# A change to a kernel

A Trainium2 kernel in raw Bass. Each change is traced through the code before it is run; then its result is given, and at the end why.

## The inputs

From the reference program:

~~~python
D_MODEL = 2048
BATCH = 1
SEQ = 256
DEPTH = 2
CHUNK = 64
NORM_EPS = 1e-6
MLSTM_HEADS = 4
MLSTM_DQK = 128
MLSTM_DV = 256
GATE_SOFTCAP = 15.0
RET_HEADS = 4
RET_DK = 256
RET_DV = 256
ROPE_BASE = 10000.0
GDN_QK_HEADS = 16
GDN_V_HEADS = 32
GDN_DK = 128
GDN_DV = 128
CONV_WIDTH = 4
D_FF = -(-8 * D_MODEL // (3 * 256)) * 256
MLSTM_QK_W = MLSTM_HEADS * MLSTM_DQK
MLSTM_V_W = MLSTM_HEADS * MLSTM_DV
RET_QK_W = RET_HEADS * RET_DK
RET_V_W = RET_HEADS * RET_DV
L0_SPLITS = [MLSTM_QK_W, MLSTM_QK_W, MLSTM_V_W, MLSTM_V_W, 2 * MLSTM_HEADS,
             RET_QK_W, RET_QK_W, RET_V_W, RET_V_W]
L0_IN_W = sum(L0_SPLITS)
L0_MIX_W = MLSTM_V_W + RET_V_W
GDN_QK_W = GDN_QK_HEADS * GDN_DK
GDN_V_W = GDN_V_HEADS * GDN_DV
GDN_CONV_C = 2 * GDN_QK_W + GDN_V_W
L1_SPLITS = [GDN_CONV_C, GDN_V_W, GDN_V_HEADS, GDN_V_HEADS]
L1_IN_W = sum(L1_SPLITS)
kernel_name = 'hybrid_mlstm_retention_gdn_trunk'
_drawn_inputs = setup_inputs
def setup_inputs(seed: int = 0) -> dict:
    key = jax.random.key(seed)
    ks = jax.random.split(key, 32)
    f32 = jnp.float32
    def dense(k, fan_in, fan_out):
        return jax.random.normal(k, (fan_in, fan_out), f32) * (fan_in ** -0.5)
    def gain(k, n):
        return 1.0 + 0.02 * jax.random.normal(k, (n,), f32)
    x = jax.random.normal(ks[0], (BATCH, SEQ, D_MODEL), f32)
    positions = jnp.broadcast_to(jnp.arange(SEQ, dtype=jnp.int32)[None, :], (BATCH, SEQ))
    i_bias = 0.1 * jax.random.normal(ks[1], (MLSTM_HEADS,), f32)
    f_bias = jnp.linspace(3.0, 6.0, MLSTM_HEADS, dtype=f32) + 0.1 * jax.random.normal(ks[2], (MLSTM_HEADS,), f32)
    dt = jnp.exp(jax.random.uniform(ks[3], (GDN_V_HEADS,), f32, minval=math.log(1e-3), maxval=math.log(1e-1)))
    return {
        'x': x,
        'positions': positions,
        'l0_norm_mix': gain(ks[4], D_MODEL),
        'l0_w_in': dense(ks[5], D_MODEL, L0_IN_W),
        'l0_gate_bias': jnp.concatenate([i_bias, f_bias]),
        'l0_mlstm_norm': gain(ks[6], MLSTM_V_W),
        'l0_w_out': dense(ks[7], L0_MIX_W, D_MODEL),
        'l0_norm_ffn': gain(ks[8], D_MODEL),
        'l0_w_gate': dense(ks[9], D_MODEL, D_FF),
        'l0_w_up': dense(ks[10], D_MODEL, D_FF),
        'l0_w_down': dense(ks[11], D_FF, D_MODEL),
        'l1_norm_mix': gain(ks[12], D_MODEL),
        'l1_w_in': dense(ks[13], D_MODEL, L1_IN_W),
        'l1_conv_w': jax.random.normal(ks[14], (CONV_WIDTH, GDN_CONV_C), f32) * (CONV_WIDTH ** -0.5),
        'l1_a_log': jnp.log(jax.random.uniform(ks[15], (GDN_V_HEADS,), f32, minval=1.0, maxval=16.0)),
        'l1_dt_bias': dt + jnp.log(-jnp.expm1(-dt)),
        'l1_gdn_norm': gain(ks[16], GDN_DV),
        'l1_w_out': dense(ks[17], GDN_V_W, D_MODEL),
        'l1_norm_ffn': gain(ks[18], D_MODEL),
        'l1_w_gate': dense(ks[19], D_MODEL, D_FF),
        'l1_w_up': dense(ks[20], D_MODEL, D_FF),
        'l1_w_down': dense(ks[21], D_FF, D_MODEL),
        'final_norm': gain(ks[22], D_MODEL),
    }
def setup_inputs(seed=0):
    import zlib
    import numpy as np
    out = dict(_drawn_inputs(seed))
    spreads = {}
    factors = {'l0_mlstm_norm': 6.029,
     'l0_norm_ffn': 3.506,
     'l1_norm_mix': 3.893,
     'l1_gdn_norm': 6.219,
     'l1_norm_ffn': 14.561,
     'final_norm': 8.017}
    for name, (base, spread) in spreads.items():
        noise = np.random.default_rng([zlib.crc32(name.encode()), seed]).standard_normal(out[name].shape)
        drawn = base * np.exp(spread * noise) if base else spread * noise
        out[name] = __import__('jax').numpy.asarray(drawn.astype(out[name].dtype))
    for name, factor in factors.items():
        out[name] = (out[name] * factor).astype(out[name].dtype)
    return out
~~~

## The kernel

This version passes the check below. Parts that the changes do not touch are left out, as marked.

~~~python
from contextlib import ExitStack
import numpy as np
import concourse.bass as bass
from concourse import mybir
F32 = mybir.dt.float32
F32R = mybir.dt.float32r
I32 = mybir.dt.int32
ALU = mybir.AluOpType
ACT = mybir.ActivationFunctionType
AX = mybir.AxisListType
P = 128
SEQ, D = 256, 2048
M = SEQ // P
KT = D // P
FF = -(-8 * D // (3 * 256)) * 256
FKT = FF // P
NB = 512
EPS = 1e-6
SLOTS = 4
MH, MDQK, MDV = 4, 128, 256
RH, RD = 4, 256
QKH, VH, GD = 16, 32, 128
CW = 4
ROUNDS = 4
LEAF = 32
HQ, HV = QKH // ROUNDS, VH // ROUNDS
# ... lines 27 to 36 left out
HALF = P // 2
# ... lines 38 to 40 left out
CONST_AT = {}
# ... lines 42 to 46 left out
def shape_constants():
    a, b = np.arange(P)[:, None], np.arange(P)[None, :]
    c = np.zeros((P, CONST_W), np.float32)
    def put(name, v):
        lo, hi = CONST_AT[name]
# ... lines 52 to 60 left out
    i, half = np.arange(LEAF)[None, :, None], np.arange(LEAF // 2)[None, None, :]
# ... lines 62 to 75 left out
UNIT0, BLOCK0, UPB = {}, {}, {}
# ... lines 77 to 81 left out
UNIT_END, BLOCK_END = _u, _b
# ... lines 83 to 125 left out
def build(nc, A, out):
    with ExitStack() as ctx:
        def sb(name, shape, dt=F32):
            return ctx.enter_context(nc.sbuf_tensor(name, shape, dt))
        def sem(name):
            return ctx.enter_context(nc.semaphore(name))
# ... lines 132 to 134 left out
        whi = sb("whi", [P, SLOTS, 2 * NB], F32R)
        wlo = sb("wlo", [P, SLOTS, 2 * NB], F32R)
        x = sb("x", [P, M, D])
        xs = sb("xs", [P, M, NB])
# ... lines 139 to 143 left out
        ssq = sb("ssq", [P, M, 4])
        mean = sb("mean", [P, M])
        rms = sb("rms", [P, M])
        rstd = sb("rstd", [P, M])
        epsc = sb("epsc", [P, 2])
# ... lines 149 to 195 left out
        A_ = at(64 * KB, [P, M, HV, P])
# ... lines 197 to 222 left out
        fgain = nc.alloc_sbuf_tensor_at("fgain", [P, D], F32, offset=hT_at)
        assert arena_end <= nc.sbuf_usable_end, (arena_end, nc.sbuf_usable_end)
        acc = [ctx.enter_context(nc.psum_tensor(f"acc{i}", [P, M, NB], F32)) for i in range(2)]
        aux = [ctx.enter_context(nc.psum_tensor(f"aux{i}", [P, 2 * NB], F32)) for i in range(2)]
# ... lines 227 to 229 left out
        raw_in = [sem(f"raw_in{i}") for i in range(SLOTS)]
        hi_done = sem("hi_done")
        lo_done = sem("lo_done")
        unit_used = sem("unit_used")
        acc_read = [sem(f"acc_read{i}") for i in range(2)]
# ... lines 235 to 238 left out
        xs_copied = sem("xs_copied")
        xt_ready = sem("xt_ready")
        xhi_done = sem("xhi_done")
        first_sq = sem("first_sq")
        first_hi = sem("first_hi")
        xlo_done = sem("xlo_done")
# ... lines 245 to 289 left out
        end_dve = sem("end_dve")
        o_sq = sem("o_sq")
        o_mean = sem("o_mean")
        o_root = sem("o_root")
        o_normed = sem("o_normed")
        o_stored = sem("o_stored")
        o_loaded = [sem(f"o_loaded{r}") for r in range(ROUNDS - 1)]
        gated = sem("gated")
# ... lines 298 to 304 stand in the diff
        def col_block(w, col):
            return w.rearrange("(k p) n -> p k n", p=P)[:, :, bass.ds(col, NB)]
        NORM_OF = {"out0": 1, "dn0": 2, "out1": 3, "dn1": 4}
        def l0_slots(mixer, w, slots=L0_SLOTS):
            if w in slots:
                next(mixer)
        def rounds(gdn, u):
            for r in range(ROUNDS):
                if FIRST_SLOT <= u - ROUND_AT[r] < ROUND_SLOTS:
                    gdn(r, u - ROUND_AT[r])
        tokens = lambda c: slice(c * P, (c + 1) * P)
        head = lambda h: slice(h * P, (h + 1) * P)
        flat = lambda t: t.rearrange("p a b -> p (a b)")
        quarter = lambda b: slice(b * LEAF, (b + 1) * LEAF)
        small = lambda slot, a, n: gate_t[:, slot, a:a + n]
        of_round = lambda slot, r, c: gate_t[:, slot, 32 * c + HV * r:32 * c + HV * r + HV]
# ... lines 321 to 324 left out
        def _(sp):
            def unit(w, u, j, col):
                sp.wait_ge(lo_done, u - (SLOTS - 1))
                sp.dma_start(wraw[:, j % SLOTS, :].rearrange("p (k n) -> p k n", k=2),
                             col_block(w, col)[:, 2 * j:2 * j + 2, :]).then_inc(raw_in[j % SLOTS], 16)
            def first_unit(w, col, j):
                sp.dma_start(wraw[:, j, :].rearrange("p (k n) -> p k n", k=2),
                             col_block(w, col)[:, 2 * j:2 * j + 2, :]).then_inc(raw_in[j], 16)
            def phase(name, n_body, lo, hi, cols, tiles=range(64)):
                upb = UPB[name]
                with sp.Fori(lo, hi) as i:
                    for b, (wt, col) in enumerate(cols(i)):
                        for j in range(upb):
                            u = UNIT0[name] + (i * n_body + b) * upb + j
                            sp.wait_ge(lo_done, u - (SLOTS - 1))
# ... lines 340 to 345 left out
            sp.dma_start(const[:, 0:P], A["shape_constants"][:, 0:P]).then_inc(first_in, 16)
            sp.dma_start(gains[:], A["gains"].rearrange("p (n k) -> p n k", n=4)).then_inc(first_in, 16)
# ... lines 348 to 361 left out
            sp.dma_start(const[:, P:], A["shape_constants"][:, P:]).then_inc(consts_in, 16)
# ... lines 363 to 366 left out
            sp.dma_start(mnorm[:], A["l0_mlstm_norm"].rearrange("(a n) -> a n", a=1).to_broadcast([P, MH * MDV])
                         ).then_inc(consts_in, 16)
            gate_columns(w0, L0_GATES, 0)
            for j in range(6, 2 * UPB["l0a"]):
                unit(w0, j, j % UPB["l0a"], L0_COLS[j // UPB["l0a"]])
            phase("l0a", 2, 1, 2, lambda i: [(w0, i * 2 * NB + L0_COLS[b]) for b in range(2)])
            phase("l0b", 2, 0, 1, lambda i: [(w0, i * 2 * NB + L0_COLS[4 + b]) for b in range(2)])
            for n in range(4):
                for b in range(2):
                    for j in range(UPB["l0c"]):
                        unit(w0, UNIT0["l0c"] + (2 * n + b) * UPB["l0c"] + j, j, L0_COLS[6 + 2 * n + b])
# ... lines 378 to 382 left out
            for b, col in enumerate(l1_cols):
                if b == 1:
                    sp.wait_ge(unit_used, UNIT0["l1"])
                    gate_columns(w1, L1_GATES, 1)
                    sp.dma_start(gnorm[:], A["l1_gdn_norm"].rearrange("(n a) -> n a", a=1)).then_inc(l1_const, 16)
                    sp.dma_start(conv_w[:], A["conv"].rearrange("p (c w) -> p c w", w=CW)).then_inc(l1_const, 16)
                    for n, g in enumerate(("l1_a_log", "l1_dt_bias")):
                        sp.dma_start(gate_t[:, 8, 32 * n:32 * n + 32], A[g].rearrange("(a n) -> a n", a=1).to_broadcast([P, 32])
                                     ).then_inc(l1_const, 16)
                for j in range(UPB["l1"]):
                    unit(w1, UNIT0["l1"] + b * UPB["l1"] + j, j, col)
            phase("out1", 2, 0, 2, lambda i: [(A["l1_w_out"], i * 2 * NB + b * NB) for b in range(2)], OUT1_W)
            phase("gu1", 2, 0, FF // NB, lambda i: [(A["l1_w_gate"], i * NB), (A["l1_w_up"], i * NB)])
            down1 = lambda i: [(A["l1_w_down"], i * 2 * NB + b * NB) for b in range(2)]
            phase("dn1", 2, 0, 1, down1)
            sp.wait_ge(unit_used, UNIT0["dn1"])
# ... lines 399 to 410 stand in the diff
                with pool.Fori(0, 2) as i:
                    for b in range(2):
                        pool.wait_ge(acc_read[b], i + (BLOCK0[name] // 2 + 1))
                        nc.gpsimd.tensor_copy(x[:, :, bass.ds(i * 2 * NB + b * NB, NB)], xs[:]).then_inc(xs_copied, 1)
            def sums_of(r, c):
                at = VH * c + HV * r
                return sums_dram[at:at + HV, :].rearrange("(a h) n -> a (h n)", a=1).to_broadcast([P, HV * P])
            def decay_rows(r):
                for c in range(M):
                    pool.dma_start(EA[:, c].rearrange("p h n -> p (h n)"), sums_of(r, c)).then_inc(ea_loaded, 16)
                for c in range(M):
                    pool.wait_ge(ea_loaded, 16 * D_AT(r, M - 1))
                    nc.gpsimd.tensor_tensor(EA[:, c], C["neg"][:, 0:P].unsqueeze(1).to_broadcast([P, HV, P]), EA[:, c], ALU.subtract
                                            ).then_inc(ea_masked, 1)
            def decay_columns(r):
# ... lines 426 to 429 left out
                for c in range(M):
                    pool.wait_ge(et_loaded, 16 * D_AT(r, M - 1))
                    nc.gpsimd.tensor_tensor(ET[:, c], C["neg_t"].unsqueeze(1).to_broadcast([P, HV, P]), ET[:, c], ALU.add
# ... lines 433 to 465 left out
            for n in range(3):
                pool.wait_ge(acc_read[n % 2], BLOCK0["dn1"] // 2 + n // 2 + 1)
                nc.gpsimd.tensor_copy(x[:, :, n * NB:(n + 1) * NB], xs[:]).then_inc(xs_copied, 1)
        @block.tensor
        def _(pe):
            def hi_products(pair, k, hi, lo, slot, kk, first):
                wh = whi[:, slot, kk * NB:(kk + 1) * NB]
                for m in range(M):
                    tok = slice(m * P, (m + 1) * P)
                    nc.tensor.matmul(pair[m], hi[:, k, tok], wh, start=first, stop=False)
                    nc.tensor.matmul(pair[m], lo[:, k, tok], wh, start=False, stop=False)
            def lo_products(pair, k, k_last, hi, slot, kk):
                wl = wlo[:, slot, kk * NB:(kk + 1) * NB]
                for m in range(M):
                    mm = nc.tensor.matmul(pair[m], hi[:, k, m * P:(m + 1) * P], wl, start=False, stop=k_last)
                return mm
            def gemm_block(name, base_u, base_b, hi, lo, slot0, parity, midway=None, fresh=False, between=None, tiles=range(64)):
                upb = UPB[name]
                if not fresh:
                    pe.wait_ge(acc_read[parity], base_b)
                for j in range(upb):
                    pair = [acc[parity][:, m, :] for m in range(M)]
                    slot = (slot0 + j) % SLOTS
                    pe.wait_ge(hi_done, base_u + (j + 1))
                    for kk in range(2):
                        hi_products(pair, tiles[2 * j] + kk, hi, lo, slot, kk, j == 0 and kk == 0)
                    pe.wait_ge(lo_done, base_u + (j + 1))
                    for kk in range(2):
                        mm = lo_products(pair, tiles[2 * j] + kk, 2 * j + kk == 2 * upb - 1, hi, slot, kk)
                    mm.then_inc(unit_used, 1)
                    if j == 3 and midway is not None:
# ... lines 497 to 502 stand in the diff
                o = aux4[2][0:w, 0:SEQ]
                for k in range(KT):
                    w_hi, w_lo = (g[layer][:, k * w:(k + 1) * w] for g in (gw_hi, gw_lo))
                    nc.tensor.matmul(o, w_hi, hT_hi[:, k, :], start=k == 0, stop=False)
                    nc.tensor.matmul(o, w_lo, hT_hi[:, k, :], start=False, stop=False)
                    mm = nc.tensor.matmul(o, w_hi, hT_lo[:, k, :], start=False, stop=k == KT - 1)
                mm.then_inc(gw_used, 1)
            def gate_transposes(layer):
                pe.wait_ge(gates_out, layer + 1)
                w = GW[layer]
                for m in range(M):
                    mm = nc.tensor.transpose(aux4[2 + m][:, 0:w], gates_T[layer][0:w, m * P:(m + 1) * P], ident[0:w, 0:w])
                mm.then_inc(gates_tr, 1)
            def transposes(src, dst, n):
                for t in range(n):
                    for m in range(M):
                        mm = nc.tensor.transpose(dst[:, t * SEQ + m * P:t * SEQ + (m + 1) * P],
                                                 src(m, t), ident)
                return mm
            def body(name, i, n_body, hi, lo, midways, fresh=(), between=None, tiles=range(64)):
                for b in range(n_body):
                    upb = UPB[name]
                    gemm_block(name, i * (n_body * upb) + (UNIT0[name] + b * upb),
                               i * (n_body // 2) + (BLOCK0[name] + b) // 2, hi, lo, b * upb, b % 2,
                               midways[b], b in fresh, between, tiles)
            xs_tile = lambda m, t: xs[:, m, t * P:(t + 1) * P]
            prod_tile = lambda m, t: prod[:, m, t * P:(t + 1) * P]
            def residual_phase(name, hi, lo, transposed, tiles=range(64), last_f=None, between=None):
                done = 4 * (NORM_OF[name] - 1)
                def xt(i, b):
                    def f():
                        pe.wait_ge(acc_read[1 - b], i + (BLOCK0[name] // 2 + b))
                        pe.wait_ge(xlo_done, i * 2 + (done + b + 3))
# ... lines 536 to 545 stand in the diff
                        pe.wait_ge(acc_read[1], BLOCK0[name] // 2 + 2)
                        transposes(xs_tile, aux[0], 4).then_inc(xt_ready, 1)
                    if w == 5:
                        pe.wait_ge(xlo_done, 4 * (NORM_OF[name] + 1))
                return between
            def ffn(name, after, n0):
                def tr(i):
                    def f():
                        pe.wait_ge(acc_read[1], i + BLOCK0[name] // 2)
# ... lines 555 to 558 left out
                body(name, 0, 2, hT_hi, hT_lo, [None, None], between=last_x_block(after))
                body(name, 1, 2, hT_hi, hT_lo, [tr(1), None])
                with pe.Fori(2, FF // NB) as i:
                    body(name, i, 2, hT_hi, hT_lo, [tr(i), None])
# ... lines 563 to 565 left out
            def projected(blocks):
                for b in range(2):
                    pe.wait_ge(acc_read[b], blocks // 2)
            def l0_mixer():
                pe.wait_ge(consts_in, 16 * 4)
                for i in range(2 * M):
                    yield
                    l0(f"rot{i}_mul")
                    for t in range(2 * RH):
                        mm = nc.tensor.transpose(aux[i % 2][:, t * P:(t + 1) * P], rot[:, t // 2, t % 2, :], ident)
                    mm.then_inc(l0_step, 1)
# ... lines 577 to 580 left out
                for dst, col in ((aux[0], QM), (aux[1], KM)):
                    mm = transposes(lambda m, t: pr[:, m, col + t * P:col + (t + 1) * P], dst, MH)
                mm.then_inc(l0_step, 1)
                for h in range(RH):
# ... lines 585 to 589 left out
                    for d in range(2):
                        mm = nc.tensor.matmul(aux4[0][:, SEQ:3 * P], krT[:, 2 * h + d, P:], qrT[:, 2 * h + d, P:],
                                              start=d == 0, stop=d == 1)
                    mm.then_inc(l0_step, 1)
# ... lines 594 to 608 left out
                for h in range(MH):
# ... lines 610 to 616 left out
                    for i in range(3):
                        mm = nc.tensor.transpose(aux4[0][:, i * P:(i + 1) * P], d_sb[:, i * P:(i + 1) * P], ident)
                    mm.then_inc(l0_step, 1)
# ... lines 620 to 645 left out
                nc.tensor.matmul(aux4[3][:, 0:64], C["after"], la, start=True, stop=True).then_inc(gate_step, 1)
            def gdn(r, s):
                def conv_transposes(b, to):
                    pe.wait_ge(acc_read[b % 2], (BLOCK0["l1"] + 4 * r + b) // 2 + 1)
                    transposes(lambda m, t: qkv[:, m, b * NB + t * P:b * NB + (t + 1) * P], to, 4).then_inc(conv_tr, 1)
                def token_major(b, to):
                    pe.wait_ge(conv_silu, TOK_AT(r, b))
                    for m in range(M):
                        for t in range(4):
                            mm = nc.tensor.transpose(to[:, m * NB + t * P:m * NB + (t + 1) * P],
                                                     conv_out[b][:, t, tokens(m)], ident)
                    mm.then_inc(tok_tr, 1)
                def products(first, to):
                    for c in range(M):
                        for h in range(HQ):
                            mm = nc.tensor.matmul(to[:, head(HQ * c + h)], qkT[:, 4 + h, tokens(c)], qkT[:, first + h, tokens(c)],
                                                  start=True, stop=True)
                    mm.then_inc(gram, 1)
                def per_head(to, left, right):
                    for h in range(HV):
                        mm = nc.tensor.matmul(to[:, head(h)], left(h), right(h), start=True, stop=True)
                    return mm
                def quarters(to, left, right):
                    for h in range(HV):
                        mm = nc.tensor.matmul(to[0:HALF, h * HALF:(h + 1) * HALF], left(h), right(h), start=True, stop=True)
                    mm.then_inc(lev_psum, 1)
                def level_q(c, to):
                    for h in range(HV):
                        for b in (0, 2):
                            mm = nc.tensor.matmul(to[quarter(b), h * LEAF:(h + 1) * LEAF], A_[quarter(b + 1), c, h, quarter(b)],
                                                  TT[quarter(b + 1), c, h, quarter(b + 1)], start=True, stop=True)
                    mm.then_inc(lev_psum, 1)
                def level_t(c, to):
                    for h in range(HV):
# ... lines 680 to 682 left out
                        mm = nc.tensor.matmul(to[quarter(1), h * LEAF:(h + 1) * LEAF], Q32[quarter(0), c, h, :],
                                              T[quarter(0), c, h, quarter(0)], start=True, stop=True)
                    mm.then_inc(lev_psum, 1)
# ... lines 686 to 713 left out
                if s == 24:
                    pe.wait_ge(gram_mask, GRAM_AT(r, "kk"))
# ... lines 716 to 766 left out
            def first_transposes(n):
                pe.wait_ge(x_in[n], 16)
                if n >= 2:
                    pe.wait_ge(xlo_done, n - 1)
                transposes(lambda m, t: x[:, m, n * NB + t * P:n * NB + (t + 1) * P], first_xt[n], 4).then_inc(xt_ready, 1)
            def first_blocks(w):
                if w in (0, 2):
                    first_transposes(2 + w // 2)
                if w in (1, 3, 5):
                    pe.wait_ge(xlo_done, (w + 3) // 2)
            first_transposes(0)
            first_transposes(1)
            pe.wait_ge(xlo_done, 1)
# ... lines 780 to 787 left out
            body("l0c", 0, 8, hT_hi, hT_lo, [None] * 8, between=lambda w: l0_slots(mixer, w + 16))
# ... lines 789 to 793 left out
            residual_phase("out0", mixT_hi, mixT_lo, True, between=last_heads)
            last_f = ffn("gu0", "out0", 0)
            residual_phase("dn0", fT_hi, fT_lo, True, last_f=last_f[0], between=last_f[1])
            last_x = last_x_block("dn0")
# ... lines 798 to 804 left out
            def between_l1(w):
# ... lines 806 to 808 left out
                if w == GATES_AT + 4:
                    gate_transposes(1)
                if w == GATES_AT + 10:
                    gdn_gates()
                rounds(gdn, w)
                if w in O_SLOTS:
                    if w == O_SLOTS[0]:
                        pe.wait_ge(o_normed, ROUNDS)
# ... lines 817 to 823 stand in the diff
            residual_phase("out1", oT_hi, oT_lo, True, OUT1_O, between=last_round)
            last_f = ffn("gu1", "out1", FF // NB)
            residual_phase("dn1", fT_hi, fT_lo, False, last_f=last_f[0], between=last_f[1])
        @block.scalar
        def _(act):
            def body(name, i, n_body, hook):
                upb = UPB[name]
                for b in range(n_body):
                    for j in range(upb):
                        w = b * upb + j
                        s = w % SLOTS
                        act.wait_ge(raw_in[s], i * (n_body * upb // SLOTS * 16) + 16 * ((UNIT0[name] + w) // SLOTS + 1))
                        if not (isinstance(i, int) and i * n_body * upb + UNIT0[name] + w < SLOTS):
                            act.wait_ge(unit_used, i * (n_body * upb) + (UNIT0[name] + w - SLOTS + 1))
                        nc.scalar.activation(whi[:, s, :], wraw[:, s, :], ACT.Copy).then_inc(hi_done, 1)
                        hook(i, b, j)
            def gate_hi(layer):
                act.wait_ge(gw_in, 16 * (layer + 1))
                nc.scalar.activation(gw_hi[layer][:], gw_raw[layer][:], ACT.Copy).then_inc(gw_hi_done, 1)
            def gates_copy(layer):
                act.wait_ge(gw_used, layer + 1)
                w = GW[layer]
                nc.scalar.activation(gates_T[layer][0:w, :], aux4[2][0:w, 0:SEQ], ACT.Copy).then_inc(gates_out, 1)
            def copy_out(name, n, parity, dst, func=ACT.Copy):
                act.wait_ge(unit_used, n * UPB[name] + (UNIT0[name] + UPB[name]))
                for m in range(M):
                    a = nc.scalar.activation(dst(m), acc[parity][:, m, :], func, scale=rstd[:, m:m + 1])
                return a.then_inc(acc_read[parity], 1)
            def root(norm):
                act.wait_ge(mean_done, norm + 1)
                nc.scalar.activation(rms[:], mean[:], ACT.Sqrt, bias=epsc[:, 0:1], scale=1.0 / D).then_inc(rms_done, 1)
                act.wait_ge(rstd_done, norm + 1)
            def squares_of(n, src):
                for m in range(M):
                    a = nc.scalar.activation(aux[1][:, m * NB:(m + 1) * NB], src(m), ACT.Square,
                                             accum_out=ssq[:, m, bass.ds(n, 1)])
                return a
            def x_hi(norm, n, xt):
                act.wait_ge(xt_ready, n + (4 * norm + 1))
                for t in range(4):
                    a = nc.scalar.activation(hT_hi[:, bass.ds(n * 4 + t, 1), :].rearrange("p a b -> p (a b)"),
                                             xt[:, t * SEQ:(t + 1) * SEQ], ACT.Copy,
                                             scale=gains[:, norm, bass.ds(n * 4 + t, 1)])
                return a
            def x_block(norm, n, src):
# ... lines 869 to 871 left out
                a.then_inc(xhi_done, 1)
            def residual_phase(name, first_block=lambda j: None):
                norm = NORM_OF[name]
                def hook(i, b, j):
                    if isinstance(i, int) and i == 0 and b == 0:
                        first_block(j)
                    if j == 7 and not (b == 0 and isinstance(i, int) and i == 0):
                        n = i * 2 + (b - 1)
                        act.drain()
                        act.wait_ge(acc_read[1 - b], i + (BLOCK0[name] // 2 + b))
                        x_block(norm, n, lambda m: xs[:, m, :])
                body(name, 0, 2, hook)
                with act.Fori(1, 2) as i:
                    body(name, i, 2, hook)
            def last_x_block(name):
                act.drain()
                act.wait_ge(acc_read[1], BLOCK0[name] // 2 + 2)
                x_block(NORM_OF[name], 3, lambda m: xs[:, m, :])
            def ffn(name, after, n0):
# ... lines 891 to 894 left out
                def hook(i, b, j):
# ... lines 896 to 900 left out
                    if b == 1 and j == 3:
                        if not (first and n0 == 0):
                            act.wait_ge(acc_read[1], i + BLOCK0[name] // 2)
# ... lines 904 to 920 left out
            def done(a):
# ... lines 922 to 1029 left out
            last_f = ffn("gu0", "out0", 0)
# ... lines 1031 to 1044 left out
            def gdn(r, s):
                def tap(b):
                    act.wait_ge(conv_tr, TOK_AT(r, b))
                    for t in range(4):
                        w = conv_tile(r, b) + t
                        a = nc.scalar.activation(conv_out[b][:, t, :], conv_psum[b][:, t * SEQ:(t + 1) * SEQ], ACT.Copy,
                                                 scale=conv_w[:, w, CW - 1:CW])
# ... lines 1052 to 1060 left out
                def output_squares(c):
                    for h in range(HV):
                        a = nc.scalar.activation(flat(k_tok[:])[:, head(h)], o_r[:, c, head(h)], ACT.Square,
                                                 accum_out=small(6, HV * c + h, 1))
# ... lines 1065 to 1075 left out
                def value_rows(b):
                    act.wait_ge(tok_tr, TOK_AT(r, b))
                    for c in range(M):
                        for h in range(4):
                            n = HV * c + 4 * (b == V1) + h
                            a = nc.scalar.activation(v_tok[int(b == V1)][:, c, h, :], aux[0][:, c * NB + h * P:c * NB + (h + 1) * P], ACT.Copy,
                                                     scale=small(3, n, 1))
                    a.then_inc(tok_copy, 1)
                def level_copy(step, dst, rows, cols):
                    for c in range(M):
                        act.wait_ge(lev_psum, LEVEL_PSUM(r, f"{step}_{c}"))
# ... lines 1087 to 1103 left out
                if s == 6:
                    nc.scalar.activation(small(2, 8, 8), small(2, 0, 8), ACT.Sqrt, bias=epsc[:, 0:1], scale=1.0).then_inc(root_set, 1)
# ... lines 1106 to 1135 left out
                if s == 27:
                    nc.scalar.activation(small(2, 32, 8), small(2, 24, 8), ACT.Sqrt, bias=epsc[:, 1:2], scale=float(GD)).then_inc(root_set, 1)
# ... lines 1138 to 1150 left out
                if s == 33:
                    act.wait_ge(end_psum, END_PSUM(r, "vn0"))
                    nc.scalar.activation(o_r[:, 0, :], aux[0][:, :], ACT.Copy).then_inc(end_act, 1)
                if s == 34:
                    if not r:
                        act.wait_ge(xs_copied, 8)
                    act.wait_ge(end_psum, END_PSUM(r, "s"))
                    nc.scalar.activation(flat(St), aux[0][:, :], ACT.Copy).then_inc(end_act, 1)
                if s == 36:
# ... lines 1160 to 1164 left out
                    nc.scalar.activation(o_r[:, 1, :], aux[0][:, :], ACT.Copy).then_inc(end_act, 1)
# ... lines 1166 to 1172 left out
                if s == 41:
                    act.wait_ge(o_mean, r + 1)
                    nc.scalar.activation(small(6, 16, 16), small(6, 16, 16), ACT.Sqrt, bias=epsc[:, 0:1], scale=1.0 / GD).then_inc(o_root, 1)
# ... lines 1176 to 1188 left out
            def o_split(n):
                act.wait_ge(o_tr, 2 * n + 2)
                for g in range(2):
                    t = O_AT[O_ORDER[n]] * HV + 4 * g
                    nc.scalar.activation(oT_hi[:, t:t + 4, :].rearrange("p a b -> p (a b)"), aux[g][:, :], ACT.Copy, scale=gnorm[:, 0:1]
                                         ).then_inc(o_hi, 1)
            def hook_l1(i, b, j):
                w = b * UPB["l1"] + j
                if w == 3:
                    last_x_block("dn0")
                if w == 4:
                    root(2)
# ... lines 1201 to 1212 left out
                    o_split(O_SLOTS.index(w - AHEAD))
            body("l1", 0, 24, hook_l1)
            def last_round(j):
                if j == 3:
                    z_out(7)
                if j == 7:
                    o_split(3)
            residual_phase("out1", last_round)
# ... lines 1221 to 1232 stand in the diff
            def body(name, i, n_body, hook):
                upb = UPB[name]
                for b in range(n_body):
                    for j in range(upb):
                        w = b * upb + j
                        s = w % SLOTS
                        dve.wait_ge(hi_done, i * (n_body * upb) + (UNIT0[name] + w + 1))
                        if not (isinstance(i, int) and i * n_body * upb + UNIT0[name] + w < SLOTS):
                            dve.wait_ge(unit_used, i * (n_body * upb) + (UNIT0[name] + w - SLOTS + 1))
                        V.tensor_tensor(wlo[:, s, :], wraw[:, s, :], whi[:, s, :].bitcast(F32), ALU.subtract).then_inc(lo_done, 1)
                        hook(i, b, j)
# ... lines 1244 to 1247 left out
            def recip(norm):
                dve.wait_ge(rms_done, norm + 1)
                V.reciprocal(rstd[:], rms[:]).then_inc(rstd_done, 1)
                dve.drain()
            def x_lo(norm, n):
                dve.wait_ge(xhi_done, n + (4 * norm + 1))
                xt = aux[0] if norm else first_xt[n]
                if norm < 4:
# ... lines 1256 to 1261 left out
                    a.then_inc(xlo_done, 1)
            def mean_square():
                V.tensor_reduce(mean[:], ssq[:], AX.X, ALU.add).then_inc(mean_done, 1)
            def residual_phase(name, first_block=lambda j: None):
                norm = NORM_OF[name]
                def add(n, parity):
                    dve.wait_ge(unit_used, n * UPB[name] + (UNIT0[name] + UPB[name]))
                    if not (norm == 1 and isinstance(n, int) and n == 0):
                        dve.wait_ge(xs_copied, n + 4 * (norm - 1))
                    dve.wait_ge(xhi_done, n + 4 * norm)
                    V.tensor_tensor(xs[:], acc[parity][:, :, :], x[:, :, bass.ds(n * NB, NB)], ALU.add
                                    ).then_inc(acc_read[parity], 1)
                def x_gain(n):
                    dve.wait_ge(consts_in, 16 * 5)
                    dve.wait_ge(xs_copied, n + 13)
                    part = x[:, :, bass.ds(n * NB, NB)]
                    V.tensor_tensor(part, part, fgain[:, bass.ds(n * NB, NB)].unsqueeze(1).to_broadcast([P, M, NB]), ALU.mult
                                    ).then_inc(x_gained, 1)
                def hook(i, b, j):
                    if b == 0 and isinstance(i, int) and i == 0:
                        first_block(j)
                        return
                    if j == 3:
                        add(i * 2 + (b - 1), (b + 1) % 2)
                    if j == 7:
                        x_lo(norm, i * 2 + (b - 1))
                    if norm == 4 and not (isinstance(i, int) and i == 0):
                        if j == 9:
                            x_gain(i * 2 + (b - 2))
                        if b == 1 and j == 12:
                            x_gain(i * 2)
                body(name, 0, 2, hook)
                with dve.Fori(1, 2) as i:
                    body(name, i, 2, hook)
                def last_x_block(j):
                    if j == 1:
                        add(3, 1)
                    if j == 3:
                        x_lo(norm, 3)
                        mean_square()
                    if j == 4:
                        recip(norm)
                return last_x_block
            def ffn(name, after, last_x_block, n0):
                norm = NORM_OF[after]
                def up(i):
                    dve.wait_ge(acc_read[0], i + BLOCK0[name] // 2)
                    dve.wait_ge(unit_used, i * (2 * UPB[name]) + UNIT0[name])
                    if isinstance(i, int) and i == 1:
                        dve.wait_ge(xs_copied, 4 * norm)
# ... lines 1312 to 1316 left out
                    a.then_inc(acc_read[1], 1)
# ... lines 1318 to 1335 left out
                def last_f(j):
# ... lines 1337 to 1361 left out
            V.memset(epsc[:, 1:2], GD * EPS).then_inc(eps_set, 1)
# ... lines 1363 to 1367 left out
            a.then_inc(xlo_done, 1)
# ... lines 1369 to 1373 left out
            def done(a):
# ... lines 1375 to 1397 left out
                V.tensor_scalar(d_rows[:, 0, :], C["after"], lf[0], None, ALU.mult)
                V.tensor_scalar(d_rows[:, 1, :], C["ones"], lf[1], None, ALU.mult)
                V.tensor_scalar(d_rows[:, 2, :], C["after"], lf[1], None, ALU.mult)
# ... lines 1401 to 1550 left out
            last_x_block = residual_phase("out0", last_heads)
            last_f = ffn("gu0", "out0", last_x_block, 0)
            last_x_block = residual_phase("dn0", last_f)
            def gdn_gates():
                dve.wait_ge(l1_const, 16 * 4)
                dve.wait_ge(gates_tr, 2)
                for m in range(M):
                    mm = slice(32 * m, 32 * m + 32)
# ... lines 1559 to 1569 left out
                for m in range(M):
                    mm = slice(32 * m, 32 * m + 32)
# ... lines 1572 to 1578 left out
            def gdn(r, s):
# ... lines 1580 to 1689 left out
                if s == 36:
                    dve.wait_ge(end_psum, END_PSUM(r, "o1"))
                    V.tensor_tensor(o_r[:, 1, :], aux[1][:, :], flat(qs[:]), ALU.add).then_inc(end_dve, 1)
# ... lines 1693 to 1701 left out
                if s == 42:
# ... lines 1703 to 1708 left out
                    V.tensor_tensor(o, o, small(6, 48, 16).unsqueeze(2).to_broadcast([P, M * HV, GD]), ALU.mult).then_inc(o_normed, 1)
            def gate(n):
# ... lines 1711 to 1714 left out
                dve.wait_ge(acc_read[n % 2], (BLOCK0["l1"] + Z_BLOCK) // 2 + n // 2 + 1)
# ... lines 1716 to 1724 left out
            def hook_l1(i, b, j):
                w = b * UPB["l1"] + j
                if b == 0:
                    last_x_block(j)
                if w == GATES_AT:
                    gate_lo(1)
                if w in (GATES_AT + 6, GATES_AT + 8, GATES_AT + 13):
                    next(gates, None)
                if w in Z_GATED:
                    gate(Z_GATED.index(w))
                rounds(gdn, w - AHEAD)
                if w - AHEAD in O_SLOTS:
                    o_split(O_SLOTS.index(w - AHEAD))
            body("l1", 0, 24, hook_l1)
# ... lines 1739 to 1757 stand in the diff
def layout(inputs):
    arrays = {f"in_{name}": np.ascontiguousarray(inputs[name]) for name in WEIGHTS}
    gains = [np.asarray(inputs[n]).reshape(KT, P).T for n in ("l0_norm_mix", "l0_norm_ffn", "l1_norm_mix", "l1_norm_ffn")]
    arrays["in_gains"] = np.ascontiguousarray(np.concatenate(gains, 1))
    conv = np.asarray(inputs["l1_conv_w"]).reshape(CW, -1, P)
    arrays["in_conv"] = np.ascontiguousarray(conv.transpose(2, 1, 0).reshape(P, -1))
    arrays["in_positions"] = np.ascontiguousarray(np.asarray(inputs["positions"]).reshape(M, P).T)
    arrays["in_shape_constants"] = shape_constants()
    return arrays
def kernel(**inputs):
# ... lines 1768 to 1773 left out
    out = nc.dram_tensor("out_y", (SEQ, D), F32, kind="ExternalOutput").ap()
    build(nc, aps, out)
    r = run_bass_kernel_spmd(nc, [arrays], core_ids=[0])
    return r.results[0]["out_y"].reshape(1, SEQ, D)
~~~

## The check

Each version is built for the chip and then run in the instruction-level simulator with its race detector on. The run must end, and the outputs must be finite and agree with the reference within bounds. A version can fail by a data race, a semaphore race, a deadlock, NaN or inf, wrong values, a read of memory that it has not written, or a refusal by the build. The simulator fills memory that was never written with NaN and refuses most reads of bytes that still belong to an earlier tile.

## Change 1, to the kernel above

~~~diff
--- before.py
+++ after.py
@@ -298,7 +298,13 @@
         o_tr = sem("o_tr")
         o_hi = sem("o_hi")
         o_lo = sem("o_lo")
-        epi_step = [sem(f"epi_step{m}") for m in range(M)]
+        half_done = sem("half_done")
+        last_added = sem("last_added")
+        last_squares = sem("last_squares")
+        last_mean = sem("last_mean")
+        last_rms = sem("last_rms")
+        last_rstd = sem("last_rstd")
+        epi_step = [[sem(f"epi_step{m}_{n}") for n in range(4)] for m in range(M)]
         l1_const = sem("l1_const")
         x_gained = sem("x_gained")
         out_done = sem("out_done")
@@ -399,12 +405,11 @@
             sp.dma_start(fgain[:], A["final_norm"].rearrange("(a n) -> a n", a=1).to_broadcast([P, D])
                          ).then_inc(consts_in, 16)
             phase("dn1", 2, 1, 2, down1)
-            half = lambda n: slice(n * D // 2, (n + 1) * D // 2)
-            for n in range(2):
-                for m in range(M):
-                    sp.wait_ge(epi_step[m], n + 1)
-                    sp.dma_start(out[m * P:(m + 1) * P, half(n)], x[:, m, half(n)]).then_inc(out_done, 16)
-            sp.wait_ge(out_done, 16 * 2 * M)
+            for m in range(M):
+                for n in (1, 0, 2, 3):
+                    sp.wait_ge(epi_step[m][n], 1)
+                    sp.dma_start(out[m * P:(m + 1) * P, n * NB:(n + 1) * NB], x[:, m, n * NB:(n + 1) * NB]).then_inc(out_done, 16)
+            sp.wait_ge(out_done, 16 * 4 * M)
         @block.gpsimd
         def _(pool):
             def keep_x(name):
@@ -497,6 +502,34 @@
                         midway()
                     if between is not None:
                         between(slot0 + j)
+            def last_gemm_block(name, hi, lo):
+                upb = UPB[name]
+                base_u, base_b = UNIT_END - upb, BLOCK_END // 2 - 1
+                units_done = lambda j: (base_u + j + 1, (base_u + j) % SLOTS)
+                pe.wait_ge(acc_read[1], base_b)
+                for j in range(upb - SLOTS):
+                    n, slot = units_done(j)
+                    pe.wait_ge(hi_done, n)
+                    for kk in range(2):
+                        hi_products([acc[1][:, m, :] for m in range(M)], 2 * j + kk, hi, lo, slot, kk, j == 0 and kk == 0)
+                    pe.wait_ge(lo_done, n)
+                    for kk in range(2):
+                        mm = lo_products([acc[1][:, m, :] for m in range(M)], 2 * j + kk, False, hi, slot, kk)
+                    mm.then_inc(unit_used, 1)
+                for m in range(M):
+                    tok = slice(m * P, (m + 1) * P)
+                    for j in range(upb - SLOTS, upb):
+                        n, slot = units_done(j)
+                        pe.wait_ge(hi_done, n)
+                        for kk in range(2):
+                            wh = whi[:, slot, kk * NB:(kk + 1) * NB]
+                            nc.tensor.matmul(acc[1][:, m, :], hi[:, 2 * j + kk, tok], wh, start=False, stop=False)
+                            nc.tensor.matmul(acc[1][:, m, :], lo[:, 2 * j + kk, tok], wh, start=False, stop=False)
+                        pe.wait_ge(lo_done, n)
+                        for kk in range(2):
+                            mm = nc.tensor.matmul(acc[1][:, m, :], hi[:, 2 * j + kk, tok], wlo[:, slot, kk * NB:(kk + 1) * NB],
+                                                  start=False, stop=j == upb - 1 and kk == 1)
+                    mm.then_inc(half_done, 1)
             def gate_products(layer):
                 pe.wait_ge(gw_lo_done, layer + 1)
                 w = GW[layer]
@@ -536,10 +569,13 @@
                         transposes(xs_tile, aux[0], 4).then_inc(xt_ready, 1)
                     return f if transposed else None
                 body(name, 0, 2, hi, lo, [last_f, xt(0, 1)], between=between, tiles=tiles)
+                if not transposed:
+                    body(name, 1, 1, hi, lo, [None])
+                    last_gemm_block(name, hi, lo)
+                    return
                 with pe.Fori(1, 2) as i:
                     body(name, i, 2, hi, lo, [xt(i, 0), xt(i, 1)], tiles=tiles)
-                if transposed:
-                    pe.wait_ge(xlo_done, done + 4 + 3)
+                pe.wait_ge(xlo_done, done + 4 + 3)
             def last_x_block(name):
                 def between(w):
                     if w == 1:
@@ -817,7 +853,7 @@
                     o_transposes(O_SLOTS.index(w))
             body("l1", 0, 24, hT_hi, hT_lo, [None] * 24, between=between_l1)
             def last_round(w):
-                if w == 7:
+                if w == 4:
                     o_transposes(3)
                 if w == 11:
                     pe.wait_ge(o_lo, 8)
@@ -1221,12 +1257,16 @@
             last_f = ffn("gu1", "out1", FF // NB)
             residual_phase("dn1", last_f)
             nc.scalar.activation(gate_t[:, 9, 0:1], epsc[:, 0:1], ACT.Sqrt)
-            last_x_block("dn1")
-            root(4)
-            act.wait_ge(x_gained, 4)
-            for n in range(2):
-                nc.scalar.activation(x[:, 1, n * D // 2:(n + 1) * D // 2], x[:, 1, n * D // 2:(n + 1) * D // 2], ACT.Copy, scale=rstd[:, 1:2]
-                                     ).then_inc(epi_step[1], 1)
+            act.drain()
+            act.wait_ge(x_gained, 1)
+            for m in range(M):
+                act.wait_ge(last_added, m + 1)
+                nc.scalar.activation(aux[1][:, m * NB:(m + 1) * NB], xs[:, m, :], ACT.Square, accum_out=ssq[:, m, 3:4]
+                                     ).then_inc(last_squares, 1)
+                act.wait_ge(last_mean, m + 1)
+                nc.scalar.activation(rms[:, m:m + 1], mean[:, m:m + 1], ACT.Sqrt, bias=epsc[:, 0:1], scale=1.0 / D).then_inc(last_rms, 1)
+                act.wait_ge(last_rstd, m + 1)
+                nc.scalar.activation(x[:, m, 0:NB], x[:, m, 0:NB], ACT.Copy, scale=rstd[:, m:m + 1]).then_inc(epi_step[m][0], 1)
         @block.vector
         def _(dve):
             V = nc.vector
@@ -1739,19 +1779,26 @@
             def last_round(j):
                 if j == 5:
                     gate(7)
-                if j == 9:
+                if j == 8:
                     o_split(3)
             last_x_block = residual_phase("out1", last_round)
             last_f = ffn("gu1", "out1", last_x_block, FF // NB)
-            last_x_block = residual_phase("dn1", last_f)
-            last_x_block(1)
-            dve.drain()
-            V.tensor_tensor(x[:, :, 3 * NB:], xs[:], fgain[:, 3 * NB:].unsqueeze(1).to_broadcast([P, M, NB]), ALU.mult).then_inc(x_gained, 1)
-            last_x_block(3)
-            last_x_block(4)
-            for n in range(2):
-                V.tensor_scalar(x[:, 0, n * D // 2:(n + 1) * D // 2], x[:, 0, n * D // 2:(n + 1) * D // 2], rstd[:, 0:1], None, ALU.mult
-                                ).then_inc(epi_step[0], 1)
+            residual_phase("dn1", last_f)
+            dve.wait_ge(xs_copied, 3 + 4 * 3)
+            dve.wait_ge(xhi_done, 3 + 4 * 4)
+            for m in range(M):
+                dve.wait_ge(half_done, m + 1)
+                V.tensor_tensor(xs[:, m, :], acc[1][:, m, :], x[:, m, 3 * NB:], ALU.add).then_inc(last_added, 1)
+                dve.drain()
+                V.tensor_tensor(x[:, m, 3 * NB:], xs[:, m, :], fgain[:, 3 * NB:], ALU.mult)
+                dve.wait_ge(last_squares, m + 1)
+                V.tensor_reduce(mean[:, m:m + 1], ssq[:, m, :], AX.X, ALU.add).then_inc(last_mean, 1)
+                dve.wait_ge(last_rms, m + 1)
+                V.reciprocal(rstd[:, m:m + 1], rms[:, m:m + 1]).then_inc(last_rstd, 1)
+                dve.drain()
+                for n in range(1, 4):
+                    V.tensor_scalar(x[:, m, n * NB:(n + 1) * NB], x[:, m, n * NB:(n + 1) * NB], rstd[:, m:m + 1], None, ALU.mult
+                                    ).then_inc(epi_step[m][n], 1)
 WEIGHTS = ["x", "l0_w_in", "l0_gate_bias", "l0_mlstm_norm", "l0_w_out", "l0_w_gate", "l0_w_up", "l0_w_down",
            "l1_w_in", "l1_a_log", "l1_dt_bias", "l1_gdn_norm", "l1_w_out", "l1_w_gate", "l1_w_up", "l1_w_down",
            "final_norm"]
~~~

### Trace

1. The diff, hunk by hunk.
 - Semaphores: six new single ones. `epi_step` becomes M lists of four.
 - SP: eight stores of one token tile by NB columns, each after its own `epi_step[m][n]`, and a final `out_done` wait of 16·8.
 - PE, new `last_gemm_block`: touches `acc[1]`, `whi`, `wlo`, `hi_done`, `lo_done`, `unit_used`, `half_done`.
 - PE, `residual_phase`: for `dn1` (transposed False) the trip `Fori(1, 2)` is replaced by `body(name, 1, 1, hi, lo, [None])` plus `last_gemm_block`, then a return.
 - PE, `last_round`: `o_transposes(3)` moves from w 7 to w 4.
 - ACT tail: per-m square, root and scaling of columns 0:NB. Touches `xs`, `aux[1]`, `ssq`, `rms`, `x`.
 - DVE: `o_split(3)` moves from j 9 to 8. The tail becomes a per-m chain over `xs`, `acc[1]`, `x`, `mean`, `rstd`.

2. Shapes first. FF = 22·256 = 5632, so FKT = 44 and a `dn1` block has 22 units of two k-tiles. Four blocks give 88 units, and `dn1` is the last phase (`UNIT_END` is used as its end). Write U for `UNIT0["dn1"]` and B for `BLOCK0["dn1"]`. Blocks 0 and 1 are trip 0; blocks 2 and 3 are trip 1. Block 2 therefore owns units U+44 to U+65, block 3 units U+66 to U+87.

3. Does `last_gemm_block` index its units rightly? `base_u = UNIT_END - upb` = U+66, and `base_b = BLOCK_END // 2 - 1` = (B+4)//2 − 1 = B//2 + 1. The former trip gave `i * (n_body * upb) + (UNIT0[name] + b * upb)` = 44 + U + 22 = U+66, and `1 + (B+1)//2`, the same for even B. The slot is (U+66+j) % 4. ACT and DVE use w % 4 with w = 22+j; with U a multiple of 4, which the `raw_in` count `(UNIT0[name] + w) // SLOTS + 1` presumes, both are (2+j) % 4. Slots agree.

4. Do the last four units, which no longer increment `unit_used`, starve a waiter? The largest wait in the ACT and DVE `body` loops is 44 + U + 43 − 4 + 1 = U+84. The 18 early units bring the count to U+66+18 = U+84, if the earlier blocks count fully. The old `add(3, 1)`, which wanted U+88, is gone. SP paces on `lo_done`. No starvation.

5. The remaining call is `body(name, 1, 1, hi, lo, [None])`. What does `body` pass for block 2? It executes
 `gemm_block(name, i * (n_body * upb) + (UNIT0[name] + b * upb), i * (n_body // 2) + (BLOCK0[name] + b) // 2, ...)`.
 With i = 1, n_body = 1, b = 0: the base unit is 1·(1·22) + U = U+22, and the block base is 1·0 + B//2 = B//2. Block 2 needs U+44 and B//2 + 1. The factor n_body multiplies the trip index, and halving n_body makes trip 1 count as one block, so the waits are those of block 1 or earlier.

6. Consequence on the slots. In block 2, j = 0 uses slot 0 (slot0 = 0), physically right for unit U+44. Its wait is `pe.wait_ge(hi_done, U+23)`; at j = 10, `hi_done` ≥ U+33; at j = 21, `hi_done` ≥ U+44. Block 1, just before on PE, already waited `hi_done` ≥ U+44 and `lo_done` ≥ U+44 at its last unit. So every wait of block 2, hi and lo, holds before it is reached.

7. Is there another line that orders block 2's reads behind ACT's and DVE's writes? ACT writes unit U+44 into `whi[:, 0, :]` after `unit_used` ≥ 44+U−4+1 = U+41, and signals `hi_done` U+45, which PE no longer asks for. DVE's `wlo` likewise signals `lo_done` U+45. The midway argument is `[None]`, `between` is not passed, and `acc_read[0]` ≥ B//2 is an old count. The next PE wait on these counters is in `last_gemm_block`, `hi_done` ≥ U+67, after block 2. Nothing orders PE's read of `whi` slot 0 for unit U+44 against ACT's write of it, and the same for slots 1 to 3 and for `wlo`. PE can even run through all 22 units, increment `unit_used` for them, and let ACT refill slots in any relation to the reads.

8. Is it instead a hang? `unit_used` still rises by 22 in block 2, only early. ACT's and DVE's waits are lower bounds, so they pass sooner. `lo_done` advances and SP goes on; `last_gemm_block` waits U+67 and gets it. No cycle appears. The values could also be wrong, if stale weights of units U+40 to U+43 still sit in the slots, but the unordered overlap comes before any output comparison.

9. Also `acc[0]`: block 2's first matmul needs block 0's `add(0, 0)` to have read it. DVE issues that at j = 3 of block 1, ahead of later lo units which PE did wait on in block 1, so DVE's queue order probably covers this part.

10. Is the moved `o_transposes(3)` at w 4 a cycle? DVE's `gate(7)` sits after unit 5's lo, ACT's `z_out(7)` after j 3. DVE's unit 5 needs `unit_used` of unit 1, already given before PE stops after unit 4. ACT's `o_split(3)` at j 7 and DVE's at 8 keep the order hi, then lo. The body of `o_transposes` is left out.

11. Tail, PSUM: `acc[1][:, 0]` and `acc[1][:, 1]` are 2 KiB each, separate banks, so DVE reading m = 0 after `half_done` 1 while PE writes m = 1 does not meet it. ACT's `aux[1]` halves are its own.

12. Tail, SBUF: DVE overwrites `xs` after `xs_copied` 15 (12 + 3 copies) and `xhi_done` 19, which covers ACT's read of block 2. ACT reads `xs[:, m, :]` after `last_added`, DVE reduces after `last_squares`, and `rms` and `rstd` hand over by their semaphores. ACT scales `x[:, m, 0:NB]` after `x_gained` ≥ 1, the increment of `x_gain(0)`; DVE handles columns NB onwards itself with a drain after `rstd`. Each store waits for its own semaphore. This closes.

13. Weighing: the chain of the tail holds, but block 2 of `dn1` runs on waits already satisfied, on every schedule, so PE's reads of `whi` and `wlo` are unordered with the ACT and DVE writes. The race detector should report that before wrong values would be compared. Forecast: a data race.

Verdict before the run: it fails with a data race (chance of passing: 3 in 100).

### Result

The version failed with a data race.

~~~text
RaceCondition: Single-core race (core 0)
READ(whi) without proper synchronization with prior op WRITE(whi) which is Activation instruction #1713, but this READ is only synchronized with Activation instructions through #1712.
Prior Instruction I-16575 : ACT Activation wait:S[unit_used]>=881 out=[dt.float32r@whi_set:[[4096, 128], [1, 1024]]] in=[dt.float32@wraw_set:[[4096, 128], [1, 1024]], 0, 1, 0] func=ActivationFunctionType.Copy  update:S[hi_done]++1
Current Instruction I-12900 :  PE Matmult wait:S[hi_done]>=863 out=[dt.float32@acc0_set:[[1024, 128], [1, 512]]] in=[dt.float32r@whi_set:[[4096, 128], [1, 512]], dt.float32r@arena26_75_set:[[11264, 128], [1, 128]]] start_tensor_calc=True stop_tensor_calc=False tile_size=(128, 128) tile_position=(0, 0) 
~~~

## Trying a fix

Step 5 found it, with the slot consequence in steps 6 and 7. With U = 840, PE's `hi_done`>=863 is U+23, while ACT's write behind `unit_used`>=881 is unit U+44. Block 2 needs bases U+44 and B//2 + 1; `last_gemm_block` already has its own right.

~~~diff
--- before.py
+++ after.py
@@ -571,5 +571,5 @@
                 body(name, 0, 2, hi, lo, [last_f, xt(0, 1)], between=between, tiles=tiles)
                 if not transposed:
-                    body(name, 1, 1, hi, lo, [None])
+                    gemm_block(name, UNIT_END - 2 * UPB[name], BLOCK_END // 2 - 1, hi, lo, 0, 0)
                     last_gemm_block(name, hi, lo)
                     return
~~~

The first `hi_done` wait of block 2 becomes 885, the count of unit U+44, and `acc_read[0]` now covers the reader of block 0. Slots and parity stay 0, as ACT and DVE write them. The counts meet `last_gemm_block` at U+67. The remaining risk is a second fault in the per-token tail or in the moved `o_transposes(3)`, whose body is left out; steps 10 to 12 argue against one, so passing is likely. Chance of passing: 88 in 100.

The patched version passed the check.

The run confirms that the patched bases end the race and that the new tail and the moved `o_transposes(3)` pass together. No run tested those hunks alone, and the patched version was not run on a chip. The patch cures the fault: it asks for the counts of block 2's own units and for the `acc_read[0]` count of block 0's reader, the same waits that the former trip gave block 2, and keeps all of the change except the faulty call.

## Why change 1 failed

The deciding rule comes from the code and the message: a read must be ordered after its producer's write, and here PE's `hi_done` wait stops short of the count that this write reaches. The Trainium skill's architecture overview says that engines run in parallel and synchronize only through semaphores, so a chip could multiply stale or half-written weights (not run).

Before the change, `body(name, i, 2, ...)` at trip 1 moved the base by two blocks, so block 2 waited for its own units.

The trace in hindsight. The forecast of a data race was right. Steps 5 and 6 and the missing order in step 7 decided it, and the pair in the message is the one in step 7, ACT's `whi` write against PE's matmul. The end of step 7 goes too far with "in any relation to the reads": ACT's write for unit n+4 still waits for the `unit_used` increment that follows PE's reads of unit n, so what is unordered is a unit's write against PE's reads for that same unit and for later ones. The `wlo` race is likely but not named. Step 8's stale values were not compared. The patched version keeps the new tail, so its pass supports steps 11 and 12 in the simulator, as it does step 10, whose `o_transposes` body is left out. Step 9 rested on a "probably" about `acc[0]`, and the patched block base makes that doubt moot.

To carry over. When a loop is peeled by calling a shared helper with a smaller block count, recompute every semaphore target that the helper derives from that count; here `n_body` also scaled the trip index.
